# A change to a kernel

A Trainium2 kernel in raw Bass. Each change is traced through the code before it is run; then its result is given, and at the end why.

## The inputs

From the reference program:

~~~python
D_MODEL = 2048
BATCH = 1
SEQ = 256
DEPTH = 1
RET_HEADS = 8
RET_DK = 128
RET_DV = 256
RET_CHUNK = 128
POOL_WINDOWS = (2, 4, 8, 16)
POOL_GROUPS = len(POOL_WINDOWS)
POOL_DIM = 1024
POOL_GDIM = POOL_DIM // POOL_GROUPS
N_BRANCH = 2
PEER_HEADS = 8
PEER_NKEYS = 128
PEER_N_EXPERTS = PEER_NKEYS * PEER_NKEYS
PEER_DKEY = 256
PEER_DHALF = PEER_DKEY // 2
PEER_TOPK = 16
PEER_BLOCK = 128
ROPE_BASE = 10000.0
EPS = 1e-6
Q_DIM = RET_HEADS * RET_DK
V_DIM = RET_HEADS * RET_DV
SPLITS = (Q_DIM, Q_DIM, V_DIM, V_DIM, POOL_DIM, N_BRANCH * D_MODEL)
IN_COLS = sum(SPLITS)
kernel_name = "hybrid_retention_pool_peer_block"
_drawn_inputs = setup_inputs
def setup_inputs(seed: int = 0) -> dict:
    key = jax.random.key(seed)
    ks = jax.random.split(key, 16)
    f32 = jnp.float32
    nrm = lambda k, shape, scale: jax.random.normal(k, shape, f32) * scale
    return {
        "x": nrm(ks[0], (BATCH, SEQ, D_MODEL), 1.0),
        "norm1_w": 1.0 + nrm(ks[1], (DEPTH, D_MODEL), 0.02),
        "w_in": nrm(ks[2], (DEPTH, D_MODEL, IN_COLS), D_MODEL ** -0.5),
        "w_ret_o": nrm(ks[3], (DEPTH, V_DIM, D_MODEL), V_DIM ** -0.5),
        "w_pool_lin": nrm(ks[4], (DEPTH, POOL_GROUPS, POOL_GDIM, POOL_GDIM), POOL_GDIM ** -0.5),
        "pool_scale": 1.0 + nrm(ks[5], (DEPTH, POOL_DIM), 0.1),
        "w_pool_o": nrm(ks[6], (DEPTH, POOL_DIM, D_MODEL), POOL_DIM ** -0.5),
        "w_out": nrm(ks[7], (DEPTH, D_MODEL, D_MODEL), D_MODEL ** -0.5),
        "norm2_w": 1.0 + nrm(ks[8], (DEPTH, D_MODEL), 0.02),
        "peer_w_q": nrm(ks[9], (DEPTH, D_MODEL, PEER_HEADS * PEER_DKEY), D_MODEL ** -0.5),
        "peer_sub_keys": nrm(ks[10], (DEPTH, 2, PEER_NKEYS, PEER_DHALF), PEER_DHALF ** -0.5),
        "peer_u": nrm(ks[11], (DEPTH, PEER_N_EXPERTS, D_MODEL), D_MODEL ** -0.5),
        "peer_v": nrm(ks[12], (DEPTH, PEER_N_EXPERTS, D_MODEL), 0.5),
        "final_norm_w": 1.0 + nrm(ks[13], (D_MODEL,), 0.02),
    }
def setup_inputs(seed=0):
    import zlib
    import numpy as np
    out = dict(_drawn_inputs(seed))
    spreads = {}
    factors = {}
    for name, (base, spread) in spreads.items():
        noise = np.random.default_rng([zlib.crc32(name.encode()), seed]).standard_normal(out[name].shape)
        drawn = base * np.exp(spread * noise) if base else spread * noise
        out[name] = __import__('jax').numpy.asarray(drawn.astype(out[name].dtype))
    for name, factor in factors.items():
        out[name] = (out[name] * factor).astype(out[name].dtype)
    return out
~~~

## The kernel

This version passes the check below. Parts that the changes do not touch are left out, as marked.

~~~python
from contextlib import ExitStack
import numpy as np
import concourse.bass as bass
from concourse import mybir
F32 = mybir.dt.float32
F32R = mybir.dt.float32r
U32 = mybir.dt.uint32
ALU = mybir.AluOpType
ACT = mybir.ActivationFunctionType
AX_X = mybir.AxisListType.X
P = 128
D = 2048
SEQ = 256
NB = SEQ // P
KC = D // P
HEADS, DK, DV = 8, 128, 256
Q_DIM, V_DIM = HEADS * DK, HEADS * DV
POOL_WINDOWS = (2, 4, 8, 16)
POOL_GROUPS, POOL_DIM = len(POOL_WINDOWS), 1024
POOL_GDIM = POOL_DIM // POOL_GROUPS
POOL_KC = POOL_DIM // P
PEER_HEADS, NKEYS, TOPK = 8, 128, 16
# ... lines 23 to 25 left out
SLAB = 1024
HALF = 512
BANKS = NB * (SLAB // HALF)
# ... lines 29 to 32 left out
MIX_COLS = GATE0
MIX_SLABS = MIX_COLS // SLAB
GATE_SLABS = 2 * D // SLAB
D_SLABS = D // SLAB
# ... lines 37 to 40 left out
S_OUT = S_POOL + D_SLABS
S_Q = S_OUT + D_SLABS
S_END = S_Q + D_SLABS
def first_tile(slab):
    short = min(max(slab - S_POOL, 0), D_SLABS)
# ... lines 46 to 62 stand in the diff
    ang = np.arange(SEQ, dtype=np.float32)[:, None] * inv_freq[None, :]
    rope = np.stack([np.cos(ang), np.sin(ang)], 1).astype(np.float32)
    log_g = np.log(1.0 - 2.0 ** (-5.0 - np.arange(HEADS, dtype=np.float64)))
# ... lines 66 to 68 left out
    mask = decay.astype(np.float32)
    band = np.zeros((NB, P, POOL_GROUPS, SEQ), np.float32)
# ... lines 71 to 75 left out
    band = np.ascontiguousarray(band.transpose(1, 2, 0, 3))
    return {
        "rope": rope,
# ... lines 79 to 85 stand in the diff
        def sb(name, shape, dt=F32):
# ... lines 87 to 109 stand in the diff
        norm_b = sb("norm_b", [P, 2 * HEADS])
        norm_c = sb("norm_c", [P, 2 * HEADS])
        top_val = sb("top_val", [P, 2, TOPK])
        top_idx = sb("top_idx", [P, 2, TOPK], U32)
        best = sb("best", [P, TOPK])
        best_pos = sb("best_pos", [P, TOPK], U32)
# ... lines 116 to 150 stand in the diff
        x_landed = sem("x_landed")
        norm1_landed = sem("norm1_landed")
        const_landed = sem("const_landed")
        norm2_landed = sem("norm2_landed")
        final_landed = sem("final_landed")
        tile_landed = [sem(f"tile_landed{s}") for s in range(W_RING)]
        tile_hi = sem("tile_hi")
        tile_lo = sem("tile_lo")
        split_free = sem("split_free")
        bank_full = sem("bank_full")
        bank_free = sem("bank_free")
# ... lines 162 to 164 left out
        rows_ready = sem("rows_ready")
# ... lines 166 to 188 left out
        q_turned = sem("q_turned")
        q_hi = sem("q_hi")
        q_lo = sem("q_lo")
# ... lines 192 to 224 stand in the diff
            def __init__(self, eng, semaphore, base=0, apart=None):
                self.eng, self.sem, self.base, self.n, self.apart = eng, semaphore, base, 0, apart
            def __call__(self, ins):
                self.n += 1
                ins.then_inc(self.sem, 1)
                self.eng.wait_ge(self.sem, self.base + self.n)
                if self.apart is not None:
                    self.eng.sem_inc(self.apart, 1)
        block = ctx.enter_context(nc.Block())
        @block.sync
        def _(sp):
            sp.dma_start(x_sb[:, :, :], a["x"].rearrange("(t p) d -> p t d", p=P)).then_inc(x_landed, 16)
            sp.dma_start(norm1, a["norm1_w"].rearrange("(o d) -> o d", o=1).to_broadcast([P, D])).then_inc(norm1_landed, 16)
            def slab_tiles(w, col, t0, kc):
                for k in range(kc):
                    if not (isinstance(t0, int) and t0 + k < W_RING):
                        sp.wait_ge(tile_lo, t0 + (k + 1 - W_RING))
                    sp.dma_start(w_raw[:, k % W_RING, :], w[k * P:(k + 1) * P, bass.ds(col, SLAB)])\
                        .then_inc(tile_landed[k % W_RING], 16)
            sp.dma_start(ident[:, :], a["ident"]).then_inc(x_landed, 16)
            slab_tiles(a["w_in"], 0, 0, KC)
            for dst, src in const_loads:
                sp.dma_start(dst, src).then_inc(const_landed, 16)
# ... lines 248 to 251 left out
            sp.wait_ge(lin_full, POOL_GROUPS)
            sp.dma_start(norm2, a["norm2_w"].rearrange("(o d) -> o d", o=1).to_broadcast([P, D])).then_inc(norm2_landed, 16)
            with sp.Fori(0, D_SLABS) as j:
                slab_tiles(a["w_pool_o"], j * SLAB, first_tile(S_POOL) + j * POOL_KC, POOL_KC)
            with sp.Fori(0, D_SLABS) as j:
# ... lines 257 to 264 stand in the diff
            sp.wait_ge(stored, 16 * NB)
# ... lines 266 to 272 stand in the diff
                    pe.wait_ge(tile_lo, t0 + k + 1)
                    for t in range(NB):
                        for h in range(2):
                            b = 2 * t + h
                            if k == 0:
                                pe.wait_ge(bank_free, 4 * s + b + 1)
# ... lines 279 to 355 left out
            pe.wait_ge(lin_lo, POOL_GROUPS)
# ... lines 357 to 366 left out
            turn(3, h2, lambda f: [(rows_ready, 2 + (f // 2) % 2 + 1)])
            pe.wait_ge(turned_lo, 32)
            pe.wait_ge(keys_split, 1)
# ... lines 370 to 382 stand in the diff
                    for c in range(8):
                        o = misc[:, 2 * t + c // 4, (c % 4) * P:(c % 4 + 1) * P]
                        lh, ll = pact_hi[:, c, t * P:(t + 1) * P], pact_lo[:, c, t * P:(t + 1) * P]
                        rh, rl = keys_hi[:, c % 2, :], keys_lo[:, c % 2, :]
                        pe.matmul(o, lh, rh, start=True, stop=False)
# ... lines 388 to 419 stand in the diff
                    r = k % W_RING
                    act.wait_ge(split_free, t0 + k + 1)
                    act.wait_ge(tile_landed[r], landed(t0, k))
                    act.activation(w_hi[:, r, :], w_raw[:, r, :], ACT.Copy).then_inc(tile_hi, 1)
            def landed(t0, k):
                return t0 * (16 // W_RING) + 16 * (k // W_RING + 1)
            def turned_high(stage):
                for f in range(8):
# ... lines 428 to 431 left out
                    act.activation(act_hi[:, c:c + 4, t * P:(t + 1) * P],
                                   misc[:, f % 4, :].rearrange("p (c t) -> p c t", c=4), ACT.Copy).then_inc(turned_hi, 1)
            def squares(n0):
                for t in range(NB):
                    step(act.activation(junk, x_sb[:, t, :], ACT.Square, accum_out=norm_a[:, t:t + 1]))
                act.sem_inc(squares_done, 1)
                act.wait_ge(norm_step, n0)
                act.activation(norm_c[:, 0:NB], norm_b[:, 0:NB], ACT.Sqrt).then_inc(root_done, 1)
# ... lines 440 to 468 left out
            for f in range(POOL_GROUPS):
                act.wait_ge(lin_full, f + 1)
                for d in range(2):
                    m = act.activation(pact_hi[:, 2 * f + d, :], misc[:, f, d * SEQ:(d + 1) * SEQ], ACT.Copy,
                                       scale=pscale[:, 2 * f + d:2 * f + d + 1])
                m.then_inc(lin_hi, 1)
            for t in range(NB):
                act.activation(rows[:, t, G0:G0 + V_DIM], rows[:, t, G0:G0 + V_DIM], ACT.Silu).then_inc(silu_done, 1)
            act.wait_ge(norm_step, 2)
            act.activation(norm_c[:, :], norm_b[:, :], ACT.Sqrt).then_inc(root_done, 1)
            act.activation(keys_hi[:, :, :], keys_raw, ACT.Copy).then_inc(keys_hi_done, 1)
            for first, last in ((0, V0 // SLAB), (V0 // SLAB, GATE_SLABS)):
                if first:
                    act.wait_ge(ret_ready, NB)
                with act.Fori(first, last) as j:
                    tiles(j * KC + first_tile(S_GATE) + W_RING, KC)
                    for b in range(BANKS):
                        act.wait_ge(bank_full, 4 * j + (4 * S_GATE + b + 1))
                        act.activation(rows[:, b // 2, bass.ds(j * SLAB + (b % 2) * HALF, HALF)], bank[:, b, :],
                                       ACT.Sigmoid).then_inc(bank_free, 1)
# ... lines 489 to 496 left out
            act.wait_ge(bank_free, 4 * S_Q + BANKS)
            squares(3)
            turned_high(3)
# ... lines 500 to 506 stand in the diff
                    act.wait_ge(q_turned, 4 * j + f + 1)
                    act.activation(pact_hi[:, 4 * g:4 * g + 4, t * P:(t + 1) * P],
# ... lines 509 to 533 stand in the diff
                act.sem_inc(squares_done, 1)
            act.wait_ge(norm_step, 4)
# ... lines 536 to 542 stand in the diff
                    r = k % W_RING
                    dve.wait_ge(tile_hi, t0 + k + 1)
                    dve.tensor_tensor(w_lo[:, r, :], w_raw[:, r, :], w_hi[:, r, :].bitcast(F32), ALU.subtract)\
                        .then_inc(tile_lo, 1)
# ... lines 547 to 556 left out
            def inverse_root(n, width):
                dve.sem_inc(norm_step, 1)
# ... lines 559 to 593 left out
            dve.wait_ge(y_copied, HEADS)
# ... lines 595 to 603 left out
            for t in range(NB):
                for h in range(HEADS):
                    y = rows[:, t, V0 + h * DV:V0 + (h + 1) * DV]
# ... lines 607 to 613 stand in the diff
            with dve.Fori(0, GATE_SLABS) as j:
                tiles(j * KC + first_tile(S_GATE) + W_RING, KC)
            turned_low(1)
            with dve.Fori(0, D_SLABS) as j:
                tiles(j * KC + first_tile(S_RET) + W_RING, KC)
                for b in range(BANKS):
                    dve.wait_ge(bank_full, 4 * j + (4 * S_RET + b + 1))
                    g = rows[:, b // 2, bass.ds(j * SLAB + (b % 2) * HALF, HALF)]
                    dve.tensor_tensor(g, g, bank[:, b, :], ALU.mult).then_inc(bank_free, 1)
            with dve.Fori(0, D_SLABS) as j:
                tiles(j * POOL_KC + first_tile(S_POOL) + W_RING, POOL_KC)
                for b in range(BANKS):
                    dve.wait_ge(bank_full, 4 * j + (4 * S_POOL + b + 1))
                    g = rows[:, b // 2, bass.ds(j * SLAB + (D + (b % 2) * HALF), HALF)]
                    dve.tensor_tensor(g, g, bank[:, b, :], ALU.mult).then_inc(bank_free, 1)
            turned_low(2)
            with dve.Fori(0, D_SLABS) as j:
                tiles(j * KC + first_tile(S_OUT) + W_RING, KC)
                for b in range(BANKS):
                    dve.wait_ge(bank_full, 4 * j + (4 * S_OUT + b + 1))
                    g = x_sb[:, b // 2, bass.ds(j * SLAB + (b % 2) * HALF, HALF)]
                    dve.tensor_tensor(g, g, bank[:, b, :], ALU.add).then_inc(bank_free, 1)
# ... lines 636 to 638 left out
            for t in range(NB):
                dve.scalar_tensor_tensor(h2[:, t, :], x_sb[:, t, :], norm_a[:, t:t + 1], norm2, ALU.mult, ALU.mult)\
                    .then_inc(rows_ready, 1)
            turned_low(3)
            def q_low(j):
                for f in range(4):
                    t, g = f // 2, f % 2
                    dve.wait_ge(q_hi, 4 * j + f + 1)
                    dve.tensor_tensor(pact_lo[:, 4 * g:4 * g + 4, t * P:(t + 1) * P],
                                      misc[:, f, :].rearrange("p (c t) -> p c t", c=4),
# ... lines 649 to 655 stand in the diff
                st(m)
                for src, val, pos in pairs:
                    dve.max_index(pos[:, 0:8], val[:, 0:8], src)
# ... lines 659 to 661 left out
                for (src, val, pos), w in zip(pairs, work):
                    m = dve.max(val[:, 8:16], w)
                st(m)
# ... lines 665 to 672 stand in the diff
                           [tmp_a[:, p * NKEYS:(p + 1) * NKEYS] for p in range(2)])
                grid = [P, TOPK, TOPK]
                cand = tmp_b[:, 0:TOPK * TOPK]
                st(dve.tensor_tensor(cand.rearrange("p (a b) -> p a b", a=TOPK),
                                     top_val[:, 0, :].unsqueeze(2).to_broadcast(grid),
                                     top_val[:, 1, :].unsqueeze(1).to_broadcast(grid), ALU.add))
                two_rounds(st, [(cand, best[:, :], best_pos[:, :])], [tmp_a[:, 0:TOPK * TOPK]])
                st(dve.tensor_scalar(gate[:, bass.ds(u, 1), :].rearrange("p u k -> p (u k)"), best[:, :], best[:, 0:1], None,
# ... lines 681 to 745 stand in the diff
            step = Steps(pool, pool_step)
            ta = rope_tmp[:, 0:SLAB].rearrange("p (c f) -> p c f", f=DK // 2)
            tb = rope_tmp[:, SLAB:2 * SLAB].rearrange("p (h c f) -> p h c f", c=2, f=DK // 2)
            pool.wait_ge(const_landed, CONSTS)
            for n in range(2):
                pool.wait_ge(bank_free, 4 * (n + 1) + 4)
                for t in range(NB):
# ... lines 753 to 763 left out
                    pool.sem_inc(rope_done, 1)
            pool.wait_ge(silu_done, NB)
# ... lines 766 to 769 left out
            for f in range(8):
                j, t, h = f // 4, (f // 2) % 2, f % 2
                col = j * SLAB + h * HALF
# ... lines 773 to 808 stand in the diff
    from concourse.bass_utils import run_bass_kernel_spmd
    host = {
# ... lines 811 to 827 left out
~~~

## The check

Each version is built for the chip and then run in the instruction-level simulator with its race detector on. The run must end, and the outputs must be finite and agree with the reference within bounds. A version can fail by a data race, a semaphore race, a deadlock, NaN or inf, wrong values, a read of memory that it has not written, or a refusal by the build. The simulator fills memory that was never written with NaN and refuses most reads of bytes that still belong to an earlier tile.

## Change 1, to the kernel above

~~~diff
--- before.py
+++ after.py
@@ -46,17 +46,12 @@
     return slab * KC - short * (KC - POOL_KC)
 TILES = first_tile(S_END)
 W_RING = 4
-GATHER_RING = 4
+U_RING = 4
+V_RING = 4
+E_RING = 4
+PICK_RING = 4
 UNITS = NB * PEER_HEADS
 HEADS_PER_SLAB = SLAB // (2 * NKEYS)
-QUARTER = HEADS_PER_SLAB
-A_MASK = NB * MIX_COLS
-A_BAND = A_MASK + HEADS * SEQ
-A_WLIN = A_BAND + POOL_GROUPS * NB * SEQ
-ARENA = A_WLIN + POOL_GROUPS * 2 * POOL_GDIM
-A_URING = NB * D
-A_VRING = A_URING + GATHER_RING * D
-assert A_VRING + GATHER_RING * D <= ARENA
 def constants():
     half = DK // 2
     inv_freq = (ROPE_BASE ** (-np.arange(half, dtype=np.float32) / half)).astype(np.float32)
@@ -79,7 +74,7 @@
         "mask": mask.reshape(P, -1),
         "band": band.reshape(P, -1),
         "ident": np.eye(P, dtype=np.float32),
-        "iota": np.tile(np.arange(TOPK, dtype=np.float32), (P, 1)),
+        "iota": np.tile(np.arange(NKEYS, dtype=np.float32), (P, 1)),
     }
 def build(nc, a, out):
     with ExitStack() as ctx:
@@ -87,23 +82,17 @@
             return ctx.enter_context(nc.sbuf_tensor(name, shape, dt))
         def sem(name):
             return ctx.enter_context(nc.semaphore(name))
-        act_hi = sb("act_hi", [P, KC, SEQ], F32R)
-        act_lo = sb("act_lo", [P, KC, SEQ], F32R)
-        pact_hi = sb("pact_hi", [P, POOL_KC, SEQ], F32R)
-        pact_lo = sb("pact_lo", [P, POOL_KC, SEQ], F32R)
-        w_hi = sb("w_hi", [P, W_RING, SLAB], F32R)
-        w_lo = sb("w_lo", [P, W_RING, SLAB], F32R)
-        w_raw = sb("w_raw", [P, W_RING, SLAB])
         x_sb = sb("x_sb", [P, NB, D])
-        arena = sb("arena", [P, ARENA])
         rope_gate = sb("rope_gate", [P, 256])
         ident = sb("ident_sb", [P, P])
-        iota = sb("iota_sb", [P, TOPK])
+        iota = sb("iota_sb", [P, NKEYS])
+        zeros = sb("zeros", [P, P])
         pscale = sb("pscale_sb", [P, POOL_KC])
+        final_w = sb("final_w", [P, D])
         keys_hi = sb("keys_hi", [P, 2, NKEYS], F32R)
         keys_lo = sb("keys_lo", [P, 2, NKEYS], F32R)
         qk_tmp = sb("qk_tmp", [P, 1024])
-        probs_diag = sb("probs_diag", [P, 768])
+        probs_picks = sb("probs_picks", [P, 1024])
         stat = sb("stat", [P, 2 * HEADS, 6])
         mean_var = sb("mean_var", [P, 2 * HEADS, 2])
         norm_a = sb("norm_a", [P, 2 * HEADS])
@@ -116,35 +105,56 @@
         pos_ab = sb("pos_ab", [P, 2, TOPK], U32)
         expert_ab = sb("expert_ab", [P, 2, TOPK])
         expert = sb("expert", [P, UNITS, TOPK], U32)
-        idx = sb("idx", [P, 3, TOPK], U32)
+        weight = sb("weight", [P, UNITS, TOPK])
+        idx_u = sb("idx_u", [P, 2, TOPK], U32)
+        idx_v = sb("idx_v", [P, 2, TOPK], U32)
         dots = sb("dots", [P, TOPK])
         gelu = sb("gelu", [P, TOPK])
         gate_sum = sb("gate_sum", [P, 2])
-        weight = sb("weight", [P, TOPK])
+        expert_f = sb("expert_f", [P, P])
+        pick_int = sb("pick_int", [P, 3, P], U32)
+        pick = sb("pick", [P, 3, P])
+        pick_now = sb("pick_now", [P, 3, TOPK])
         rope = rope_gate[:, :].rearrange("p (t c f) -> p t c f", t=NB, c=2)
         gate = rope_gate[:, :].rearrange("p (u k) -> p u k", u=UNITS)
         keys_raw = expert[:, :, :].bitcast(F32).rearrange("p u k -> p (u k)").rearrange("p (h k) -> p h k", h=2)
         qk_t = qk_tmp[:, :].rearrange("p (r n t) -> p r n t", r=2, n=4)
         tmp_a, tmp_b = qk_tmp[:, 0:512], qk_tmp[:, 512:768]
         key_score = qk_tmp[:, 768:1024]
-        probs = probs_diag[:, :].rearrange("p (r t) -> p r t", r=2)
-        diag = probs_diag[:, 0:4 * P].rearrange("p (r t) -> p r t", r=4)
-        zeros = probs_diag[:, 4 * P:5 * P]
-        rows = arena[:, 0:NB * MIX_COLS].rearrange("p (t c) -> p t c", t=NB)
-        mask = arena[:, A_MASK:A_BAND].rearrange("p (h c) -> p h c", h=HEADS)
-        band = arena[:, A_BAND:A_WLIN].rearrange("p (g s t) -> p g s t", g=POOL_GROUPS, s=NB)
-        w_lin = arena[:, A_WLIN:ARENA].rearrange("p (g c d) -> p g c d", g=POOL_GROUPS, c=2)
+        staged = qk_tmp[:, :].rearrange("p (r b t) -> p r b t", r=4, b=NB)
+        probs = probs_picks[:, 0:768].rearrange("p (r t) -> p r t", r=2)
+        onehot = probs_picks[:, :].rearrange("p (r c k) -> p r c k", r=PICK_RING, c=2)
+        with ExitStack() as lay:
+            def first(name, shape, dt=F32):
+                return lay.enter_context(nc.sbuf_tensor(name, shape, dt))
+            act_hi = first("act_hi", [P, KC, SEQ], F32R)
+            act_lo = first("act_lo", [P, KC, SEQ], F32R)
+            pact_hi = first("pact_hi", [P, POOL_KC, SEQ], F32R)
+            pact_lo = first("pact_lo", [P, POOL_KC, SEQ], F32R)
+            w_hi = first("w_hi", [P, W_RING, SLAB], F32R)
+            w_lo = first("w_lo", [P, W_RING, SLAB], F32R)
+            w_raw = first("w_raw", [P, W_RING, SLAB])
+            rows = first("rows", [P, NB, MIX_COLS])
+            w_lin = first("w_lin", [P, POOL_GROUPS, 2, POOL_GDIM])
+        with ExitStack() as lay:
+            lay.enter_context(nc.sbuf_tensor("under_tables", [P, 2 * KC * SEQ], F32))
+            mask = lay.enter_context(nc.sbuf_tensor("mask_sb", [P, HEADS, SEQ], F32))
+            band = lay.enter_context(nc.sbuf_tensor("band_sb", [P, POOL_GROUPS, NB, SEQ], F32))
+        with ExitStack() as lay:
+            lay.enter_context(nc.sbuf_tensor("under_u_ring", [P, 6 * KC * SEQ], F32))
+            u_ring = lay.enter_context(nc.sbuf_tensor("u_ring", [P, U_RING, D], F32))
+        spread = [sb(f"spread{b}", [P, NKEYS, P]) for b in range(NB)]
+        h2 = sb("h2", [P, NB, D])
+        v_room = sb("v_room", [P, V_RING, D // 2])
+        e_ring = h2[:, :, :].rearrange("p b (r c) -> p (b r) c", r=2)
+        v_ring = v_room[:, :, :]
         h_rows = rows[:, :, 0:D]
         norm1 = rows[:, 0, D:2 * D]
-        norm2 = arena[:, A_WLIN:A_WLIN + D]
-        h2 = arena[:, 0:NB * D].rearrange("p (t c) -> p t c", t=NB)
-        u_ring = arena[:, A_URING:A_VRING].rearrange("p (r c) -> p r c", r=GATHER_RING)
-        v_ring = arena[:, A_VRING:A_VRING + GATHER_RING * D].rearrange("p (r c) -> p r c", r=GATHER_RING)
-        junk = arena[:, A_URING:A_URING + D]
-        q_rows = (junk.rearrange("p (t c) -> p t c", t=NB), w_raw[:, 0:2, :])
+        norm2 = v_room[:, 2:4, :].rearrange("p r c -> p (r c)")
+        junk = v_room[:, 0:2, :].rearrange("p r c -> p (r c)")
+        q_rows = v_room[:, 0:2, :]
         pooled = rows[:, 0, 0:2 * SLAB].rearrange("p (k t) -> p k t", k=POOL_KC)
         rope_tmp = rows[:, 0, G0:G0 + 2 * SLAB]
-        final_w = w_raw[:, 2:4, :].rearrange("p r c -> p (r c)")
         bank = ctx.enter_context(nc.psum_tensor("bank", [P, BANKS, HALF], F32))
         misc = ctx.enter_context(nc.psum_tensor("misc", [P, 4, HALF], F32))
         scores_all = misc[:, :, :].rearrange("p b c -> p (b c)")
@@ -192,33 +202,41 @@
         key_scores = sem("key_scores")
         topk_done = sem("topk_done")
         exp_done = sem("exp_done")
-        u_landed = [sem(f"u_landed{s}") for s in range(GATHER_RING)]
-        v_landed = [sem(f"v_landed{s}") for s in range(GATHER_RING)]
+        u_landed = [sem(f"u_landed{s}") for s in range(U_RING)]
+        v_landed = [sem(f"v_landed{s}") for s in range(V_RING)]
+        e_landed = [sem(f"e_landed{s}") for s in range(E_RING)]
         u_free = sem("u_free")
         v_free = sem("v_free")
-        idx_copied = sem("idx_copied")
-        dots_ready = sem("dots_ready")
+        e_free = sem("e_free")
         gelu_ready = sem("gelu_ready")
-        weight_ready = sem("weight_ready")
-        diag_ready = sem("diag_ready")
+        block_weighted = sem("block_weighted")
+        picks_turned = sem("picks_turned")
+        picks_ready = sem("picks_ready")
+        onehot_ready = sem("onehot_ready")
+        onehot_free = sem("onehot_free")
+        spread_copied = sem("spread_copied")
+        staged_ready = sem("staged_ready")
         y_peer_full = sem("y_peer_full")
         zeros_ready = sem("zeros_ready")
         dve_step = sem("dve_step")
         act_step = sem("act_step")
         pool_step = sem("pool_step")
         final_ready = sem("final_ready")
+        pick_copied = sem("pick_copied")
+        idx_doubled = sem("idx_doubled")
         dve_passed = sem("dve_passed")
         pool_passed = sem("pool_passed")
         stored = sem("stored")
-        V_AHEAD = 2 * TOPK
+        AHEAD = TOPK
         const_loads = [
             (keys_raw, a["peer_sub_keys"].rearrange("d (p k) -> d p k", p=2)),
             (rope, a["rope"].rearrange("(t p) c f -> p t c f", p=P)),
             (iota[:, :], a["iota"]),
+            (final_w[:, :], a["final_norm_w"].rearrange("(o d) -> o d", o=1).to_broadcast([P, D])),
             (pscale[:, :], a["pool_scale"]),
-            (arena[:, A_MASK:A_BAND], a["mask"]),
-            (arena[:, A_BAND:A_WLIN], a["band"]),
-            (w_lin, a["w_pool_lin"].rearrange("g (c p) d -> p g c d", p=P)),
+            (mask[:, :, :], a["mask"].rearrange("p (h t) -> p h t", h=HEADS)),
+            (band[:, :, :, :], a["band"].rearrange("p (g s t) -> p g s t", g=POOL_GROUPS, s=NB)),
+            (w_lin[:, :, :, :], a["w_pool_lin"].rearrange("g (c p) d -> p g c d", p=P)),
         ]
         CONSTS = 16 * len(const_loads)
         class Steps:
@@ -257,8 +275,13 @@
                 slab_tiles(a["w_out"], j * SLAB, first_tile(S_OUT) + j * KC, KC)
             with sp.Fori(0, D_SLABS) as j:
                 slab_tiles(a["peer_w_q"], j * SLAB, first_tile(S_Q) + j * KC, KC)
-            sp.wait_ge(tile_lo, TILES)
-            sp.dma_start(final_w, a["final_norm_w"].rearrange("(o d) -> o d", o=1).to_broadcast([P, D])).then_inc(final_landed, 16)
+            lower = a["peer_v"].rearrange("(i j) d -> j i d", j=NKEYS)
+            sp.wait_ge(u_free, AHEAD + U_RING + UNITS * TOPK)
+            with sp.Fori(0, NKEYS // E_RING) as i:
+                for r in range(E_RING):
+                    sp.wait_ge(e_free, i * E_RING + r + 1)
+                    sp.dma_start(e_ring[:, r, :], lower[bass.ds(i * E_RING + r, 1), :, 0:D // 2].rearrange("o i d -> i (o d)"))\
+                        .then_inc(e_landed[r], 16)
             for b in range(NB):
                 sp.wait_ge(final_ready, b + 1)
                 sp.dma_start(out[b * P:(b + 1) * P, :], h2[:, b, :]).then_inc(stored, 16)
@@ -266,7 +289,8 @@
         @block.tensor
         def _(pe):
             pe.sem_inc(split_free, W_RING)
-            pe.sem_inc(v_free, GATHER_RING + V_AHEAD)
+            pe.sem_inc(e_free, E_RING)
+            pe.sem_inc(onehot_free, PICK_RING)
             def slab(s, t0, kc, hi, lo):
                 for k in range(kc):
                     r = k % W_RING
@@ -370,13 +394,13 @@
             for j in range(D_SLABS):
                 slab(S_Q + j, first_tile(S_Q + j), KC, act_hi, act_lo)
                 if j:
-                    pe.wait_ge(topk_done, 2 * QUARTER * j)
+                    pe.wait_ge(topk_done, 2 * HEADS_PER_SLAB * j)
                 for f in range(4):
                     t, g = f // 2, f % 2
                     pe.wait_ge(bank_free, 4 * (S_Q + j) + BANKS + f + 1)
                     for c in range(4):
                         m = pe.transpose(misc[:, f, c * P:(c + 1) * P],
-                                         q_rows[j][:, t, (4 * g + c) * P:(4 * g + c + 1) * P], ident[:, :])
+                                         q_rows[:, t, (4 * g + c) * P:(4 * g + c + 1) * P], ident[:, :])
                     m.then_inc(q_turned, 1)
                 pe.wait_ge(q_lo, 4 * (j + 1))
                 for t in range(NB):
@@ -388,32 +412,41 @@
                         pe.matmul(o, lh, rl, start=False, stop=False)
                         m = pe.matmul(o, ll, rh, start=False, stop=True)
                     m.then_inc(key_scores, 1)
+            pe.wait_ge(topk_done, UNITS)
+            for b in range(NB):
+                pe.wait_ge(block_weighted, b + 1)
+                pe.transpose(bank[:, 0, 0:P], expert_f[:, :], ident[:, :])
+                pe.transpose(bank[:, 0, P:2 * P], weight[:, b * PEER_HEADS:(b + 1) * PEER_HEADS, :].rearrange("p u k -> p (u k)"),
+                             ident[:, :]).then_inc(picks_turned, 1)
+                with pe.Fori(b * PEER_HEADS, (b + 1) * PEER_HEADS) as i:
+                    for n in range(TOPK):
+                        pe.wait_ge(onehot_ready, i * TOPK + n + 1)
+                        if n % 4 == 0:
+                            pe.wait_ge(spread_copied, i * 4 + n // 4 + 1)
+                        m = pe.matmul(misc[:, n // 4, (n % 4) * P:(n % 4 + 1) * P], onehot[:, n % PICK_RING, 0, :],
+                                      onehot[:, n % PICK_RING, 1, :], start=True, stop=True)
+                        m.then_inc(onehot_free, 1)
             pe.wait_ge(zeros_ready, 1)
-            pe.wait_ge(bank_free, 4 * S_END + 4)
-            pe.wait_ge(topk_done, UNITS)
-            for acc in (bank, misc):
-                for n in range(4):
-                    pe.matmul(acc[:, n, :], zeros, x_sb[:, 0, n * HALF:(n + 1) * HALF], start=True, stop=False,
-                              skip_group_check=True)
-            for quarter in range(4):
-                acc = (bank, misc)[quarter % 2]
-                with pe.Fori(quarter * QUARTER, (quarter + 1) * QUARTER) as u:
-                    for k in range(TOPK):
-                        r = k % GATHER_RING
-                        pe.wait_ge(diag_ready, u * TOPK + k + 1)
-                        pe.wait_ge(v_landed[r], u * (16 * TOPK // GATHER_RING) + 16 * (k // GATHER_RING + 1))
-                        for n in range(4):
-                            m = pe.matmul(acc[:, n, :], diag[:, k % GATHER_RING, :], v_ring[:, r, n * HALF:(n + 1) * HALF],
+            pe.wait_ge(picks_ready, NB)
+            blank = zeros[:, :].unsqueeze(1).to_broadcast([P, HALF // P, P])
+            for n in range(BANKS):
+                pe.matmul(bank[:, n, :], zeros[:, :], blank, start=True, stop=False, skip_group_check=True)
+            with pe.Fori(0, NKEYS // E_RING) as i:
+                for r in range(E_RING):
+                    pe.wait_ge(staged_ready, i * E_RING + r + 1)
+                    pe.wait_ge(e_landed[r], i * 16 + 16)
+                    for b in range(NB):
+                        for h in range(2):
+                            m = pe.matmul(bank[:, 2 * b + h, :], staged[:, r, b, :], e_ring[:, r, h * HALF:(h + 1) * HALF],
                                           start=False, stop=False, skip_group_check=True)
-                        m.then_inc(v_free, 1)
-            for acc in (bank, misc):
-                for n in range(4):
-                    m = pe.matmul(acc[:, n, :], zeros, x_sb[:, 0, n * HALF:(n + 1) * HALF], start=False, stop=True,
-                                  skip_group_check=True)
+                    m.then_inc(e_free, 1)
+            for n in range(BANKS):
+                m = pe.matmul(bank[:, n, :], zeros[:, :], blank, start=False, stop=True, skip_group_check=True)
             m.then_inc(y_peer_full, 1)
         @block.scalar
         def _(act):
             act.sem_inc(bank_free, BANKS)
+            act.sem_inc(spread_copied, 4)
             step = Steps(act, act_step)
             def tiles(t0, n):
                 for k in range(n):
@@ -500,7 +533,7 @@
             def q_copy(j):
                 for b in range(BANKS):
                     act.wait_ge(bank_full, 4 * (S_Q + j) + b + 1)
-                    act.activation(q_rows[j][:, b // 2, (b % 2) * HALF:(b % 2 + 1) * HALF], bank[:, b, :], ACT.Copy)\
+                    act.activation(q_rows[:, b // 2, (b % 2) * HALF:(b % 2 + 1) * HALF], bank[:, b, :], ACT.Copy)\
                         .then_inc(bank_free, 1)
                 for f in range(4):
                     t, g = f // 2, f % 2
@@ -509,25 +542,49 @@
                                    misc[:, f, :].rearrange("p (c t) -> p c t", c=4), ACT.Copy).then_inc(q_hi, 1)
             def numerators(u0, n):
                 act.activation(gate[:, bass.ds(u0, n), :], gate[:, bass.ds(u0, n), :], ACT.Exp).then_inc(exp_done, n)
+            def gelu_unit(u):
+                act.wait_ge(u_free, u * TOPK + (AHEAD + U_RING + TOPK))
+                act.activation(gelu[:, :], dots[:, :], ACT.Gelu).then_inc(gelu_ready, 1)
+            def spread_out(b, i, n):
+                act.wait_ge(onehot_free, i * TOPK + (4 * n + 4 + PICK_RING))
+                t0 = i * TOPK + (4 * n - b * P)
+                act.activation(spread[b][:, :, bass.ds(t0, 4)], misc[:, n, :].rearrange("p (t k) -> p k t", t=4), ACT.Copy)\
+                    .then_inc(spread_copied, 1)
             tiles(first_tile(S_Q) + W_RING, KC)
             q_copy(0)
-            with act.Fori(0, 3) as i:
-                act.wait_ge(topk_done, 2 * i + 2)
-                numerators(2 * i, 2)
-                tiles(i * W_RING + (first_tile(S_Q + 1) + W_RING), W_RING)
+            act.wait_ge(topk_done, 4)
+            numerators(0, 4)
+            tiles(first_tile(S_Q + 1) + W_RING, W_RING)
+            gelu_unit(0)
             act.wait_ge(topk_done, 8)
-            numerators(6, 2)
+            numerators(PEER_HEADS, 4)
+            tiles(first_tile(S_Q + 1) + 2 * W_RING, 2 * W_RING)
+            gelu_unit(1)
             q_copy(1)
+            gelu_unit(2)
+            act.wait_ge(topk_done, 12)
+            numerators(4, 4)
+            for u in range(3, 6):
+                gelu_unit(u)
             act.wait_ge(topk_done, UNITS)
-            numerators(8, 8)
-            with act.Fori(0, UNITS) as u:
-                act.wait_ge(dots_ready, u + 1)
-                act.activation(gelu[:, :], dots[:, :], ACT.Gelu).then_inc(gelu_ready, 1)
-                act.wait_ge(weight_ready, u + 1)
-                for k in range(TOPK):
-                    act.wait_ge(v_free, u * TOPK + (V_AHEAD + k + 1))
-                    act.activation(diag[:, k % GATHER_RING, :], ident[:, :], ACT.Copy, scale=weight[:, k:k + 1])\
-                        .then_inc(diag_ready, 1)
+            numerators(PEER_HEADS + 4, 4)
+            for u in range(6, 8):
+                gelu_unit(u)
+            with act.Fori(PEER_HEADS, UNITS) as u:
+                for n in range(4):
+                    spread_out(0, u - PEER_HEADS, n)
+                gelu_unit(u)
+            with act.Fori(PEER_HEADS, UNITS) as i:
+                for n in range(4):
+                    spread_out(1, i, n)
+            act.wait_ge(spread_copied, 4 + SEQ // 4)
+            with act.Fori(0, NKEYS // E_RING) as i:
+                for r in range(E_RING):
+                    act.wait_ge(e_free, i * E_RING + r + 1)
+                    for b in range(NB):
+                        m = act.activation(staged[:, r, b, :], spread[b][:, bass.ds(i * E_RING + r, 1), :]
+                                           .rearrange("p o t -> p (o t)"), ACT.Copy)
+                    m.then_inc(staged_ready, 1)
             for b in range(NB):
                 act.wait_ge(resid_ready, b + 1)
                 step(act.activation(junk, x_sb[:, b, :], ACT.Square, accum_out=norm_a[:, b:b + 1]))
@@ -536,7 +593,8 @@
             act.activation(norm_c[:, 0:NB], norm_b[:, 0:NB], ACT.Sqrt).then_inc(root_done, 1)
         @block.vector
         def _(dve):
-            dve.sem_inc(u_free, GATHER_RING)
+            dve.sem_inc(u_free, AHEAD + U_RING)
+            dve.sem_inc(v_free, AHEAD + V_RING)
             step = Steps(dve, dve_step)
             def tiles(t0, n):
                 for k in range(n):
@@ -607,7 +665,7 @@
                     n = t * HEADS + h
                     m = dve.tensor_scalar(y, y, mean_var[:, n, 0:1], norm_a[:, n:n + 1], ALU.subtract, ALU.mult)
                 m.then_inc(y_normed, 1)
-            dve.memset(zeros, 0.0).then_inc(zeros_ready, 1)
+            dve.memset(zeros[:, :], 0.0).then_inc(zeros_ready, 1)
             dve.wait_ge(keys_hi_done, 1)
             dve.tensor_tensor(keys_lo[:, :, :], keys_raw, keys_hi[:, :, :].bitcast(F32), ALU.subtract)\
                 .then_inc(keys_split, 1)
@@ -649,7 +707,6 @@
                                       pact_hi[:, 4 * g:4 * g + 4, t * P:(t + 1) * P].bitcast(F32), ALU.subtract)\
                         .then_inc(q_lo, 1)
             TOPK_STEPS = 16
-            topk_base = step.n
             def two_rounds(st, pairs, work):
                 for src, val, pos in pairs:
                     m = dve.max(val[:, 0:8], src)
@@ -665,8 +722,8 @@
                 for (src, val, pos), w in zip(pairs, work):
                     m = dve.max_index(pos[:, 8:16], val[:, 8:16], w)
                 st(m)
-            def top_experts(slab_no, n, u):
-                st = Steps(dve, dve_step, u * TOPK_STEPS + topk_base, dve_passed)
+            def top_experts(n, u, base):
+                st = Steps(dve, dve_step, base, dve_passed)
                 s = key_score[:, :]
                 st(dve.tensor_copy(s, scores_all[:, bass.ds(n * 2 * NKEYS, 2 * NKEYS)]))
                 two_rounds(st, [(s[:, p * NKEYS:(p + 1) * NKEYS], top_val[:, p, :], top_idx[:, p, :]) for p in range(2)],
@@ -681,65 +738,107 @@
                                      ALU.subtract))
                 dve.tensor_single_scalar(pos_ab[:, 0, :], best_pos[:, :], 4, ALU.logical_shift_right)
                 st(dve.tensor_single_scalar(pos_ab[:, 1, :], best_pos[:, :], TOPK - 1, ALU.bitwise_and))
-                pick = tmp_a[:, :].rearrange("p (h k j) -> p h k j", h=2, k=TOPK)
+                hits = tmp_a[:, :].rearrange("p (h k j) -> p h k j", h=2, k=TOPK)
                 for p in range(2):
-                    m = dve.tensor_tensor(pick[:, p, :, :], pos_ab[:, p, :].unsqueeze(2).to_broadcast(grid),
-                                          iota[:, :].unsqueeze(1).to_broadcast(grid), ALU.is_equal)
+                    m = dve.tensor_tensor(hits[:, p, :, :], pos_ab[:, p, :].unsqueeze(2).to_broadcast(grid),
+                                          iota[:, 0:TOPK].unsqueeze(1).to_broadcast(grid), ALU.is_equal)
                 st(m)
                 for p in range(2):
-                    m = dve.tensor_tensor(pick[:, p, :, :], pick[:, p, :, :],
+                    m = dve.tensor_tensor(hits[:, p, :, :], hits[:, p, :, :],
                                           top_idx[:, p, :].unsqueeze(1).to_broadcast(grid), ALU.mult)
                 st(m)
-                st(dve.tensor_reduce(expert_ab[:, :, :], pick, AX_X, ALU.add))
+                st(dve.tensor_reduce(expert_ab[:, :, :], hits, AX_X, ALU.add))
                 st(dve.scalar_tensor_tensor(expert[:, bass.ds(u, 1), :].rearrange("p u k -> p (u k)"), expert_ab[:, 0, :],
                                             float(NKEYS), expert_ab[:, 1, :], ALU.mult, ALU.add))
                 assert st.n <= TOPK_STEPS
                 if st.n < TOPK_STEPS:
                     dve.sem_inc(dve_step, TOPK_STEPS - st.n)
                 dve.sem_inc(topk_done, 1)
+            def top_heads(j, b, h, n=2):
+                before = step.n
+                with dve.Fori(0, n) as i:
+                    top_experts(i + (b * HEADS_PER_SLAB + h), i + (b * PEER_HEADS + j * HEADS_PER_SLAB + h),
+                                i * TOPK_STEPS + before)
+                step.n += n * TOPK_STEPS
+            UNIT_STEPS = 3
+            def dot_products(u0, n):
+                before = step.n
+                b = u0 // PEER_HEADS
+                with dve.Fori(u0, u0 + n) as u:
+                    st = Steps(dve, dve_step, (u - u0) * UNIT_STEPS + before)
+                    for k in range(TOPK):
+                        r = k % U_RING
+                        dve.wait_ge(u_landed[r], u * (16 * TOPK // U_RING) + 16 * (k // U_RING + 1))
+                        dve.tensor_tensor_reduce(out=u_ring[:, r, :], in0=u_ring[:, r, :], in1=h2[:, b, :], scale=1.0,
+                                                 scalar=0.0, op0=ALU.mult, op1=ALU.add, accum_out=dots[:, k:k + 1])\
+                            .then_inc(u_free, 1)
+                    g = gate[:, bass.ds(u, 1), :].rearrange("p u k -> p (u k)")
+                    dve.wait_ge(exp_done, 4 if u0 < 4 else 12 if u0 < 8 else 16)
+                    st(dve.tensor_reduce(gate_sum[:, 0:1], g, AX_X, ALU.add))
+                    st(dve.reciprocal(gate_sum[:, 1:2], gate_sum[:, 0:1]))
+                    dve.wait_ge(gelu_ready, u + 1)
+                    st(dve.scalar_tensor_tensor(weight[:, bass.ds(u, 1), :].rearrange("p u k -> p (u k)"), gelu[:, :],
+                                                gate_sum[:, 1:2], g, ALU.mult, ALU.mult))
+                step.n += n * UNIT_STEPS
+            def turn_picks(b):
+                step(dve.tensor_copy(expert_f[:, :], expert[:, b * PEER_HEADS:(b + 1) * PEER_HEADS, :].rearrange("p u k -> p (u k)")))
+                dve.sem_inc(block_weighted, 1)
+                dve.wait_ge(picks_turned, b + 1)
+                if b:
+                    dve.wait_ge(onehot_ready, P)
+                dve.tensor_copy(pick[:, 2, :], bank[:, 0, P:2 * P])
+                step(dve.tensor_copy(pick_int[:, 0, :], bank[:, 0, 0:P]))
+                dve.tensor_single_scalar(pick_int[:, 1, :], pick_int[:, 0, :], 7, ALU.logical_shift_right)
+                step(dve.tensor_single_scalar(pick_int[:, 2, :], pick_int[:, 0, :], NKEYS - 1, ALU.bitwise_and))
+                step(dve.tensor_copy(pick[:, 0:2, :], pick_int[:, 1:3, :]))
+                dve.sem_inc(picks_ready, 1)
             tiles(first_tile(S_Q) + W_RING, KC)
             q_low(0)
             dve.wait_ge(key_scores, 2)
-            with dve.Fori(0, 3) as i:
-                for e in range(2):
-                    top_experts(0, 2 * i + e, 2 * i + e)
-                tiles(i * W_RING + (first_tile(S_Q + 1) + W_RING), W_RING)
-            for n in (6, 7):
-                top_experts(0, n, n)
+            top_heads(0, 0, 0, 4)
+            tiles(first_tile(S_Q + 1) + W_RING, W_RING)
+            dot_products(0, 1)
+            top_heads(0, 1, 0, 4)
+            tiles(first_tile(S_Q + 1) + 2 * W_RING, 2 * W_RING)
+            dot_products(1, 1)
             q_low(1)
             dve.wait_ge(key_scores, 4)
-            with dve.Fori(0, 8) as n:
-                top_experts(1, n, n + 8)
-            base = topk_base + UNITS * TOPK_STEPS
-            UNIT_STEPS = TOPK + 2
-            for quarter in range(4):
-                b = quarter % 2
-                with dve.Fori(quarter * QUARTER, (quarter + 1) * QUARTER) as u:
-                    st = Steps(dve, dve_step, u * UNIT_STEPS + base)
+            dot_products(2, 1)
+            top_heads(1, 0, 0, 4)
+            dot_products(3, 1)
+            top_heads(1, 1, 0)
+            dot_products(4, 1)
+            top_heads(1, 1, 2)
+            dot_products(5, 3)
+            turn_picks(0)
+            dot_products(PEER_HEADS, PEER_HEADS)
+            turn_picks(1)
+            with dve.Fori(0, PEER_HEADS) as i:
+                for n in range(TOPK):
+                    dve.wait_ge(onehot_free, i * TOPK + (P + n + 1))
+                    key = [pick[:, c, bass.ds(i * TOPK + n, 1)] for c in range(3)]
+                    dve.tensor_scalar(onehot[:, n % PICK_RING, 0, :], iota[:, :], key[0], None, ALU.is_equal)
+                    dve.tensor_scalar(onehot[:, n % PICK_RING, 1, :], iota[:, :], key[1], key[2], ALU.is_equal, ALU.mult)\
+                        .then_inc(onehot_ready, 1)
+            for b in range(NB):
+                before = step.n
+                with dve.Fori(b * PEER_HEADS, (b + 1) * PEER_HEADS) as u:
+                    acc = x_sb[:, b, D // 2:D]
                     for k in range(TOPK):
-                        r = k % GATHER_RING
-                        dve.wait_ge(u_landed[r], u * (16 * TOPK // GATHER_RING) + 16 * (k // GATHER_RING + 1))
-                        st(dve.tensor_tensor_reduce(out=u_ring[:, r, :], in0=u_ring[:, r, :], in1=h2[:, b, :], scale=1.0,
-                                                    scalar=0.0, op0=ALU.mult, op1=ALU.add, accum_out=dots[:, k:k + 1]))
-                        dve.sem_inc(u_free, 1)
-                    dve.sem_inc(dots_ready, 1)
-                    g = gate[:, bass.ds(u, 1), :].rearrange("p u k -> p (u k)")
-                    dve.wait_ge(exp_done, u + 1)
-                    st(dve.tensor_reduce(gate_sum[:, 0:1], g, AX_X, ALU.add))
-                    st(dve.reciprocal(gate_sum[:, 1:2], gate_sum[:, 0:1]))
-                    dve.wait_ge(gelu_ready, u + 1)
-                    dve.wait_ge(diag_ready, u * TOPK)
-                    dve.scalar_tensor_tensor(weight[:, :], gelu[:, :], gate_sum[:, 1:2], g, ALU.mult, ALU.mult)\
-                        .then_inc(weight_ready, 1)
-            step.base, step.n = base + UNITS * UNIT_STEPS, 0
+                        r = k % V_RING
+                        dve.wait_ge(v_landed[r], u * (16 * TOPK // V_RING) + 16 * (k // V_RING + 1))
+                        dve.wait_ge(v_free, u * TOPK + (AHEAD + V_RING + k))
+                        dve.scalar_tensor_tensor(acc, v_ring[:, r, :], weight[:, bass.ds(u, 1), k:k + 1].rearrange("p u k -> p (u k)"),
+                                                 acc, ALU.mult, ALU.add).then_inc(v_free, 1)
             dve.wait_ge(y_peer_full, 1)
-            for b, acc in enumerate((bank, misc)):
-                step(dve.tensor_tensor(x_sb[:, b, :], x_sb[:, b, :], acc[:, :, :].rearrange("p b c -> p (b c)"), ALU.add))
+            dve.wait_ge(v_free, AHEAD + V_RING + UNITS * TOPK)
+            for b in range(NB):
+                step(dve.tensor_tensor(x_sb[:, b, 0:D // 2], x_sb[:, b, 0:D // 2],
+                                       bank[:, 2 * b:2 * b + 2, :].rearrange("p b c -> p (b c)"), ALU.add))
                 dve.sem_inc(resid_ready, 1)
             norm_factor(4, 4)
-            dve.wait_ge(final_landed, 16)
             for b in range(NB):
-                dve.scalar_tensor_tensor(h2[:, b, :], x_sb[:, b, :], norm_a[:, b:b + 1], final_w, ALU.mult, ALU.mult)\
+                dve.scalar_tensor_tensor(h2[:, b, :], x_sb[:, b, :], norm_a[:, b:b + 1], final_w[:, :], ALU.mult, ALU.mult)\
                     .then_inc(final_ready, 1)
         @block.gpsimd
         def _(pool):
@@ -773,36 +872,63 @@
                 pool.wait_ge(bank_free, 4 * (S_POOL + 1) + f + 1)
                 pool.tensor_tensor(rows[:, t, col:col + HALF], rows[:, t, col:col + HALF], rows[:, t, D + col:D + col + HALF],
                                    ALU.add).then_inc(mixed_ready, 1)
-            def take_idx(u, slot, n):
-                pool.wait_ge(topk_done, u + 1)
-                pool.wait_ge(v_free, u * TOPK + GATHER_RING)
-                pool.tensor_copy(idx[:, slot, :], expert[:, bass.ds(u, 1), :].rearrange("p u k -> p (u k)"))\
-                    .then_inc(idx_copied, 1)
-                pool.wait_ge(idx_copied, u + 1)
-            def gather(table, ring, landed, slot, k):
+            def take_idx(u, idx, slot, free, ring):
+                pool.wait_ge(free, u * TOPK + ring)
+                step_at(u, pool.tensor_copy(idx[:, slot, :], expert[:, bass.ds(u, 1), :].rearrange("p u k -> p (u k)")))
+            def gather(table, ring, landed, free, idx, u, slot, k):
+                r = k % ring.shape[1]
+                pool.wait_ge(free, u * TOPK + (AHEAD + k + 1))
+                pool.sem_inc(pool_passed, 1)
                 pool.indirect_dma_start(
-                    out=ring[:, k % GATHER_RING, :], out_offset=None, in_=table,
+                    out=ring[:, r, :], out_offset=None, in_=table,
                     in_offset=bass.IndirectOffsetOnAxis(ap=idx[:, slot, k:k + 1], axis=0),
-                ).then_inc(landed[k % GATHER_RING], 16)
-            def gather_u(u, slot, k):
-                pool.wait_ge(u_free, u * TOPK + k + 1)
+                ).then_inc(landed[r], 16)
+            base = [step.n]
+            def step_at(u, ins):
+                ins.then_inc(pool_step, 1)
+                pool.wait_ge(pool_step, u + (base[0] + 1))
                 pool.sem_inc(pool_passed, 1)
-                gather(a["peer_u"], u_ring, u_landed, slot, k)
-            def gather_v(u, slot, k):
-                pool.wait_ge(v_free, u * TOPK + (V_AHEAD + k + 1))
+            def gathers_u(u, slot, first_block_tokens):
+                take_idx(u, idx_u, slot, u_free, U_RING)
+                for k in range(TOPK):
+                    gather(a["peer_u"], u_ring, u_landed, u_free, idx_u, u, slot, k)
+                    if first_block_tokens is not None and k >= U_RING and k % 3 == 1:
+                        i, n0 = first_block_tokens, (k - U_RING) // 3 * 4
+                        if n0 == 0:
+                            pool.wait_ge(picks_ready, 1)
+                            step2(i, pool.tensor_copy(pick_now[:, :, :], pick[:, :, bass.ds(i * TOPK, TOPK)]))
+                        for n in range(n0, n0 + 4):
+                            pool.wait_ge(onehot_free, i * TOPK + n + 1)
+                            pool.sem_inc(pool_passed, 1)
+                            pool.tensor_scalar(onehot[:, n % PICK_RING, 0, :], iota[:, :], pick_now[:, 0, n:n + 1], None,
+                                               ALU.is_equal)
+                            pool.tensor_scalar(onehot[:, n % PICK_RING, 1, :], iota[:, :], pick_now[:, 1, n:n + 1],
+                                               pick_now[:, 2, n:n + 1], ALU.is_equal, ALU.mult).then_inc(onehot_ready, 1)
+            def step2(i, ins):
+                ins.then_inc(pick_copied, 1)
+                pool.wait_ge(pick_copied, i + 1)
                 pool.sem_inc(pool_passed, 1)
-                gather(a["peer_v"], v_ring, v_landed, slot, k)
-            take_idx(0, 0, 0)
-            for k in range(TOPK):
-                gather_u(0, 0, k)
-            with pool.Fori(0, (UNITS - 1) // 3) as i:
-                for m in range(3):
-                    take_idx(3 * i + m + 1, (m + 1) % 3, 0)
+            def units_u(u0, n, found, tokens=False):
+                pool.wait_ge(topk_done, found)
+                with pool.Fori(u0 // 2, (u0 + n) // 2) as i:
+                    for m in range(2):
+                        gathers_u(2 * i + m, m, 2 * i + (m - PEER_HEADS) if tokens else None)
+            found_after = lambda j, b, h: j * 2 * HEADS_PER_SLAB + b * HEADS_PER_SLAB + h
+            units_u(0, 2, found_after(0, 0, 2))
+            units_u(2, 2, found_after(0, 0, 4))
+            units_u(4, 4, found_after(1, 0, 4))
+            units_u(8, 8, found_after(1, 1, 4), True)
+            base[0] += UNITS
+            upper = a["peer_v"].rearrange("e (s c) -> (e s) c", s=2)
+            pool.wait_ge(rows_ready, 2 * NB)
+            with pool.Fori(0, UNITS // 2) as i:
+                for m in range(2):
+                    u = 2 * i + m
+                    take_idx(u, idx_v, m, v_free, V_RING)
+                    pool.tensor_scalar(idx_v[:, m, :], idx_v[:, m, :], 2.0, 1.0, ALU.mult, ALU.add).then_inc(idx_doubled, 1)
+                    pool.wait_ge(idx_doubled, u + 1)
                     for k in range(TOPK):
-                        gather_u(3 * i + m + 1, (m + 1) % 3, k)
-                        gather_v(3 * i + m, m, k)
-            for k in range(TOPK):
-                gather_v(UNITS - 1, (UNITS - 1) % 3, k)
+                        gather(upper, v_ring, v_landed, v_free, idx_v, u, m, k)
 def kernel(x, norm1_w, w_in, w_ret_o, w_pool_lin, pool_scale, w_pool_o, w_out, norm2_w, peer_w_q,
            peer_sub_keys, peer_u, peer_v, final_norm_w):
     import concourse.bacc as bacc
~~~

### Trace

1. The hunks, in order.
- Constants: `GATHER_RING` becomes `U_RING`, `V_RING`, `E_RING`, `PICK_RING` (all 4); the arena offsets go; `iota` grows to 128.
- Allocation: the arena becomes three overlaid layouts, then `spread`, `h2`, `v_room`; new `weight` per unit, `idx_u`, `idx_v`, `pick*`, `expert_f`, `zeros`, `final_w`.
- Semaphores: `e_*`, `onehot_*`, `spread_copied`, `staged_ready`, `picks_*`, `block_weighted`; `AHEAD` is 16. Constants list: mask, band, final weight.
- SP: streams the lower half of `peer_v` into `e_ring`.
- PE: one `q_rows`, pick transposes, one-hot matmuls in `misc`, accumulation in `bank`.
- ACT: interleaved `gelu_unit`, `spread_out`, `staged`.
- DVE: reordered top-k, `dot_products`, `turn_picks`, block-1 one-hots, upper-half sum in `x_sb`.
- Pool: U gathers with block-0 one-hots, then V gathers with doubled indices.

2. Space, in bytes per partition. Permanent before the layouts: x_sb 16384, rope_gate 1024, ident/iota/zeros 1536, pscale 32, final_w 8192, keys 2048, qk_tmp 4096, probs_picks 4096, stat and mean_var 512, norms 192, top 256, best 128, pos_ab and expert_ab 256, expert and weight 2048, idx 256, dots and gelu 128, gate_sum 8, expert_f 512, pick_int and pick 3072, pick_now 192: 44968. The first layout is 16+16+8+8+16+16+16+56+8 = 160 KiB (rows with 7168 columns per block). The later one is 64+64+16+16 = 160 KiB. Total 208808, against about 212992 usable by the Trainium skill's SBUF page. About 4 KiB remain.

3. Addresses in KiB from the layout base: act_hi 0, act_lo 16, pact_hi 32, pact_lo 40, w_hi 48, w_lo 64, w_raw 80, rows 96–152, w_lin 152–160. Mask is 32–40, band 40–48, u_ring 96–128, spread0 0–64, spread1 64–128, h2 128–144, v_room 144–160.

4. Does mask or band die before pact is written? `pact_hi` is first written at ACT's `act.wait_ge(lin_full, f + 1)`. Slot pair f of pact_lo lies exactly on band group f, which feeds lin group f. Mask must be finished before lin; the retention lines that order that are left out. ACT's part before lin and `y_copied` fit, but this rests on unseen lines.

5. Are junk, q_rows, norm2 and h2 safe over rows? `squares(3)` follows `act.wait_ge(bank_free, 4 * S_Q + BANKS)`, when the output projection is drained, hence its transposed rows are read. Norm2 lies on w_lin and loads after `lin_full` 4. The single `q_rows` is rewritten in `q_copy(1)` after `bank_full` of slab S_Q+1; PE issues the slab-0 transposes before those matmuls, and the TensorE page says matmuls complete in program order. V gathers wait `rows_ready` 4 (norm2 read) and come after `topk_done` 16 (q_rows read). Closed.

6. U ring counts. u_free starts at 20. Gather N = 16u+k waits N+17, so N-4 is consumed. Trip 0 passes at 17; N=4 needs 21, one consumed; N=255 needs 272. `take_idx` waits 16u+4, meaning unit u-2 is consumed (20+16(u-1)), matching two index slots. ACT's gelu waits 16u+36, all of unit u; for u=15 that is 276 = 20+256.

7. Could the interleaved order deadlock? DVE finds units 0–3 (topk 4), ACT exponentiates (exp 4), tiles 4, gelu 0. DVE's unit 0 needs gathers that Pool starts at topk 2. DVE then finds 8–11 (topk 8), ACT exp 8, tiles 8, gelu 1; tile counts 4+8 equal the former 3×4. PE's slab-1 transposes wait topk 8. After q_copy(1), gelu 2; DVE runs unit 2, finds 4–7 (12), ACT exp 12, gelus 3–5; DVE finds 12–15 (16), ACT exp 16. The waits 4, 12, 16 by u0 cover gates 0–3, 4–7, 8–15. Pool's found_after values 2, 4, 12, 16 fit. No cycle.

8. Units 8–15 interlock: ACT does four `spread_out` before `gelu_unit(u)`. Pool makes one-hots at k = 4, 7, 10, 13 with n0 = 0, 4, 8, 12. Gather 13 needs DVE to consume only k=9, which needs no gelu of this unit. PE needs `spread_copied` 4i+n//4+1, satisfied by the four initial credits and the previous i. Does DVE's `turn_picks(0)` precede? Yes, `picks_ready` 1 comes before `dot_products(8, 8)`. Progress holds.

9. One-hot semaphore: Pool makes increments 1–128, DVE 129–256. Can they mix? DVE's `dve.wait_ge(onehot_ready, P)` precedes its first increment and its overwrite of `pick`. Slot reuse: N+1 on a count starting at 4 means N-4 was multiplied. ACT waits 16i+4n+8, all four matmuls of its bank, before reading it, and PE returns to that bank only after the copy. The bank conflict question closes.

10. Bank 0 with the transposes: PE's last slab-1 transpose waited bank_free 4(S_Q+1)+8, that is every bank drained. DVE reads bank 0 after `picks_turned`; PE rewrites it after `block_weighted` 2, and zeroes it after `pe.wait_ge(picks_ready, NB)`. One-hots use misc, freed by topk 16.

11. Spread overlays: spread0 covers act, pact, w_hi, whose readers end before PE's topk 16 wait, passed to ACT through `onehot_free`. Spread1 covers w_lo, w_raw, u_ring; ACT reaches it after gelu 15, so all u reads are done. e_ring covers h2; SP waits u_free 276, every dot product done.

12. Values: the one-hot product gives [i1, i2] for a token; spread is [i1, i2, t]; staged takes column i2; `lower` "j i d" gives row i1 for that j. Expert is i1*128+i2, matching shift 7 and mask 127. Upper half: 2e+1 in "(e s) c", exact in fp32. Both halves land in their columns of x_sb. The PSUM page's rule holds: each bank has one start=True over all partitions, then adds.

13. The `acc` chain reads what the previous DVE instruction wrote; the vector page says such a read needs a semaphore. The line `dve.wait_ge(v_free, u * TOPK + (AHEAD + V_RING + k))` waits for all N earlier ones: 20 at N=0, 275 at N=255. Gather N waits N+17. Closed.

14. Tail: DVE waits y_peer_full and v_free 276 before resid; ACT's junk then overwrites dead v slots. h2 is rewritten after PE's last e read. final_w is in the constants, 8 loads, CONSTS 128; DVE's own wait on it is left out, though DVE uses iota from the same list.

15. Operand legality: Pool touches only SBUF; DVE adds take one PSUM input. Dynamic pointer scalars (`pick`, `weight`) and the size-1 merges in `lower` and `weight` depend on the builder; the Trainium skill does not say. The broadcast `blank` has 512 columns, matching the bank.

16. Weighing: no fault found in the printed counts. The riskiest access is ACT writing spread1 over u_ring, closed by `act.wait_ge(u_free, u * TOPK + (AHEAD + U_RING + TOPK))` at u=15. Residual risk lies in the mask overlay and build rules for dynamic scalars. The forecast is a pass.

Verdict before the run: it passes the check (chance of passing: 70 in 100).

### Result

The version passed the check.

## Why change 1 passed

A near version failed with a data race:

~~~text
RaceCondition: Single-core race (core 0)
READ(spread1) without proper synchronization with prior op WRITE(spread1) which is Activation instruction #499, but this READ is only synchronized with Activation instructions through #498.
Prior Instruction I-4314 : ACT Activation out=[dt.float32@spread1_set:R[Activation_tmp_4312][[16384, 128], [128, 128], [1, 4]]] in=[dt.float32@misc_set:[[2048, 128], [1, 128], [128, 4]], 0, 1, 0] func=ActivationFunctionType.Copy  update:S[spread_copied]++1
[cut]
~~~

From that version to this one:

~~~diff
--- before.py
+++ after.py
@@ -578,5 +578,5 @@
                 for n in range(4):
                     spread_out(1, i, n)
-            act.wait_ge(topk_done, UNITS)
+            act.wait_ge(spread_copied, 4 + SEQ // 4)
             with act.Fori(0, NKEYS // E_RING) as i:
                 for r in range(E_RING):
@@ -888,4 +888,5 @@
                 ins.then_inc(pool_step, 1)
                 pool.wait_ge(pool_step, u + (base[0] + 1))
+                pool.sem_inc(pool_passed, 1)
             def gathers_u(u, slot, first_block_tokens):
                 take_idx(u, idx_u, slot, u_free, U_RING)
~~~

The easiest break lies inside ACT. Its last `spread_out(1, i, n)` writes four token columns of `spread[1]`, and the `staged` loop then reads `spread[b][:, bass.ds(i * E_RING + r, 1), :]`, which spans every token. The first `e_free` waits do not protect that read: PE credits `E_RING` = 4 at the start, so they pass at once.

The line that holds it is `act.wait_ge(spread_copied, 4 + SEQ // 4)`. The count starts at 4 and 16 units add four copies each, so 4 + 64 = 68 is reached only when every copy has completed.

The near version had `act.wait_ge(topk_done, UNITS)` there, which says nothing about ACT's own writes. Its message names Activation #499, I-4314, writing `spread1` from `misc` with `update:S[spread_copied]++1`, and a READ synchronized only through #498. The reader's id is not printed, but the `staged` copy on ACT is the only instruction in the code that reads `spread`.

The deciding rule comes from the message: outside TensorE, issue order on one engine does not order a read after a write. The engines' pipelines are deep, so a wait on the same engine's own semaphore is often required. The other differing line, `pool.sem_inc(pool_passed, 1)` in `step_at`, is not tied to this message. The near version on a chip: not run.

The trace in hindsight. The pass was forecast, but the trace missed the risk that the near version shows. Steps 11 and 12 treat `spread` as an overlay and as values, and none asks whether ACT's `staged` read waits for ACT's own last copies; `act.wait_ge(spread_copied, 4 + SEQ // 4)` is never quoted. Step 13 applied that very rule to DVE's `acc`, and 16 chose the overwrite of `u_ring` as riskiest instead; its closing count, 276, is right. Step 4 (mask) and the `final_w` part of 14 rested on left-out lines, 15 on unknown builder behaviour. The pass settles these for the checker only: the build took the dynamic scalars, the space fitted, and no race was reported on the mask overlay.

To carry over. When a change makes one engine read back a buffer that its own earlier instructions wrote, look for an explicit drain, or for a wait on a semaphore that those writes or a later compute instruction of that engine increment, and recount that wait to the last write, initial credits included.
